# A change to a kernel

A Trainium2 kernel in raw Bass. Each change is traced through the code before it is run; then its result is given, and at the end why.

## The inputs

From the reference program:

~~~python
D_MODEL = 1024
BATCH = 1
SEQ = 512
DEPTH = 1
MEM_LEN = 256
SSM_WIDTH = 512
SSM_GROUP = 16
SSM_GROUPS = SSM_WIDTH // SSM_GROUP
SSM_STATE = 64
SSM_DT_MIN = 1e-3
SSM_DT_MAX = 1e-1
SSM_EIG_CLIP = -1e-4
N_HEADS = 16
N_KV_HEADS = 4
HEAD_DIM = 64
GQA_GROUP = N_HEADS // N_KV_HEADS
CMP_BLOCK = 32
CMP_STRIDE = 16
CMP_HIDDEN = 256
SLC_BLOCK = 64
SLC_TOP_N = 8
WINDOW = 512
Q_BLOCK = 64
SEL_BIG = 1e9
X_HEADS = 4
X_HEAD_DIM = D_MODEL // X_HEADS
D_FF = 256 * ((8 * D_MODEL + 3 * 256 - 1) // (3 * 256))
DEEPNORM_ALPHA = (2.0 * DEPTH) ** 0.25
DEEPNORM_BETA = (8.0 * DEPTH) ** -0.25
LN_EPS = 1e-5
Q_WIDTH = N_HEADS * HEAD_DIM
KV_WIDTH = 2 * N_KV_HEADS * HEAD_DIM
IN_SPLITS = (SSM_WIDTH, Q_WIDTH, KV_WIDTH, KV_WIDTH, KV_WIDTH, 3 * N_HEADS, 2 * D_MODEL)
IN_WIDTH = sum(IN_SPLITS)
kernel_name = "hybrid_s5_nsa_deepnorm_layer"
~~~

The reference program's inputs, by name, type and shape:

~~~text
x: float32 [1, 512, 1024]
mem: float32 [1, 256, 1024]
ln_emb_g: float32 [1024]
ln_emb_b: float32 [1024]
w_in: float32 [1, 1024, 5168]
ssm_a_re: float32 [1, 32, 64]
ssm_a_im: float32 [1, 32, 64]
ssm_b_re: float32 [1, 32, 64, 16]
ssm_b_im: float32 [1, 32, 64, 16]
ssm_c_re: float32 [1, 32, 16, 64]
ssm_c_im: float32 [1, 32, 16, 64]
ssm_d: float32 [1, 512]
ssm_log_dt: float32 [1, 32]
ssm_w_glu: float32 [1, 512, 512]
ssm_b_glu: float32 [1, 512]
ssm_w_out: float32 [1, 512, 1024]
cmp_pos: float32 [1, 2, 32, 64]
cmp_w1: float32 [1, 2, 2048, 256]
cmp_b1: float32 [1, 2, 256]
cmp_w2: float32 [1, 2, 256, 64]
nsa_w_out: float32 [1, 1024, 1024]
w_out: float32 [1, 1024, 1024]
ln1_g: float32 [1, 1024]
ln1_b: float32 [1, 1024]
xattn_w_q: float32 [1, 1024, 1024]
xattn_w_kv: float32 [1, 1024, 2048]
xattn_w_o: float32 [1, 1024, 1024]
ln2_g: float32 [1, 1024]
ln2_b: float32 [1, 1024]
ffn_w_in: float32 [1, 1024, 5632]
ffn_w_out: float32 [1, 2816, 1024]
ln3_g: float32 [1, 1024]
ln3_b: float32 [1, 1024]
~~~

## The kernel

This version passes the check below. Parts that the changes do not touch are left out, as marked.

~~~python
import math
from contextlib import ExitStack
import concourse.bass as bass
from concourse import mybir
ALU = mybir.AluOpType
ACT = mybir.ActivationFunctionType
AX = mybir.AxisListType
F32 = mybir.dt.float32
F32R = mybir.dt.float32r
P = 128
D = 1024
T = 512
KT = D // P
MEM = 256
NG, GC, NS = 32, 16, 64
NGP = NG // 2
CH = 8
NCH = T // CH
NH, NKV, HD = 16, 4, 64
NCMP = 31
DFF = 2816
KF = DFF // P
XH = 4
ALPHA = 2.0 ** 0.25
EPS = 1e-5
MASKED = -1e30
MAX_FLOOR = -1e25
SLOPES = [2.0 ** (-8.0 * (h + 1) / NH) for h in range(NH)]
TWO_PI = 2 * math.pi
PI_A = 6.28125
PI_B = 0.0019340515136719
PI_C = TWO_PI - PI_A - PI_B
ROUND = 1.5 * 2.0 ** 23
C_U, C_Q, C_KVC, C_KVS, C_KVW, C_GN, C_GM = 0, 512, 1536, 2048, 2560, 3072, 3120
STAGES = [("u", 4), ("kvc", 4), ("q", 8), ("k", 4), ("gmixa", 6), ("glu", 2), ("gmixb", 2), ("sso", 4), ("v", 4),
          ("gmixc", 8), ("nsa", 8), ("wx", 16),
          ("xv", 8), ("xq", 8), ("xo", 8), ("fin", 2 * KF), ("fout", KF)]
BLOCKS = {}
UNITS = 4 * NH * 2
SCORE_BANKS = (0, 1, 6)
XSCORE_BANKS, XTURN = (2, 3, 0, 1), 3
DELTA_BANK = (0, 5)
H0_BANKS, CT_BANKS = (2, 3, 4, 5, 0, 1, 6, 7), (1, 6)
TURN, PV = 8, 10
RING = 10
O_STEP = 11
TURN_BANKS = (2, 3, 7)
def unit(u):
    return 4 * (u // 16 % 2) + u % 16 // 4, u // 2 % 2, u % 2, 3 - u // 32
# ... lines 50 to 53 left out
NBLOCKS = _at
FOUR_FROM = BLOCKS["wx"] + 2
def build(nc, I, out):
    KB = 1024
    BASE = 16512
    RG = 72 * KB
    RX = 104 * KB
    RC = 202 * KB
    def at(name, shape, off, dt=F32):
        return nc.alloc_sbuf_tensor_at(name, shape, dt, offset=BASE + int(off))
# ... lines 64 to 70 left out
    G = at("G", [P, 2 * KT, T], RX)
# ... lines 72 to 75 left out
    ET = at("ET", [P, 2, 8, NGP], RC + 1536)
# ... lines 77 to 103 left out
    LP = at("LP", [P, 2, 8, NGP], RG + 24 * KB)
    LD = at("LD", [P, 2, 8, NGP], RG + 25 * KB)
    FP = at("FP", [P, 2, 8, NGP], RG + 26 * KB)
# ... lines 107 to 112 left out
    Cbd = at("Cbd", [P, 2, NGP, 2, GC], RX + 8 * KB)
# ... lines 114 to 116 left out
    H = at("H", [P, 2, NGP, NCH + 1], RX + 48 * KB)
    Ptmp = at("Ptmp", [P, NGP, CH, GC], RG + 4 * KB)
    skip = at("skip", [P, NG, GC], RG + 14 * KB)
    UT = at("UT", [P, NG, NCH], RX + 57 * KB)
    U1 = at("U1", [P, NG, 4, GC], RX + 57 * KB)
    Pw = at("Pw", [P, 2, NGP, CH, GC], RX + 65 * KB)
# ... lines 123 to 136 left out
    VA = at("VA", [P, 4, 512], RX + 32 * KB)
# ... lines 138 to 149 left out
    Vbd = at("Vbd", [P, NKV, 4, HD], RX + 88 * KB)
    PTc = [at(f"PTc{i}", [P, NKV, P], RX + (94, 96, 48, 50)[i] * KB) for i in range(4)]
# ... lines 152 to 173 left out
    row3 = [at(f"row3{i}", [P, D], RX + (64 + 4 * i) * KB) for i in range(2)]
    st3 = at("st3", [P, 4, 2, 6], RX + 72 * KB)
    mv3 = at("mv3", [P, 4, 2], RX + 72 * KB + 192)
    sd3 = at("sd3", [P, 4], RX + 72 * KB + 224)
    otok = [at(f"otok{i}", [P, D], (40 + 4 * i) * KB) for i in range(4)]
    ctx = ExitStack()
    with ctx:
        def sem(name):
            return ctx.enter_context(nc.semaphore(name))
        bank = [ctx.enter_context(nc.psum_tensor(f"bank{i}", [P, 512], F32)) for i in range(8)]
# ... lines 184 to 203 left out
        pw_ready, cbd_ready, o_ready = sem("pw_ready"), sem("cbd_ready"), sem("o_ready")
        m_built, m7_ready, m_moved, wst_turned, wst_ready = sem("m_built"), sem("m7_ready"), sem("m_moved"), sem("wst_turned"), sem("wst_ready")
# ... lines 206 to 236 left out
        half_ready, shift_ready, delta_sum, delta_ready, dsq_ready, ctr_ready = (
            sem("half_ready"), sem("shift_ready"), sem("delta_sum"), sem("delta_ready"), sem("dsq_ready"),
            sem("ctr_ready"))
        sg_ready, sf_ready, shi_ready, slo_ready, fout_done = (
            sem("sg_ready"), sem("sf_ready"), sem("shi_ready"), sem("slo_ready"), sem("fout_done"))
        alpha_ready, row3_landed = sem("alpha_ready"), sem("row3_landed")
        var3_ready, sd3_ready, rstd3_ready, norm3_done = (
            sem("var3_ready"), sem("sd3_ready"), sem("rstd3_ready"), sem("norm3_done"))
        out_ready, out_stored = [sem("out_ready0"), sem("out_ready1")], sem("out_stored")
        block = ctx.enter_context(nc.Block())
        w_in, wX = I["w_in"][0], {k: I[k][0] for k in (
            "ssm_w_glu", "ssm_w_out", "nsa_w_out", "w_out", "xattn_w_q", "xattn_w_kv", "xattn_w_o",
            "ffn_w_in", "ffn_w_out")}
        def rows(w):
            return w.rearrange("(k p) n -> p k n", p=P)
        TA = {"kvc": 2, "q": 6, "k": 14, "gmixa": 18, "gmixb": 24, "gmixc": 26}
        TA_END = 34
        TD = {"sso": 2, "nsa": 10, "wx": 18, "xq": 34, "xo": 42, "fout": 50}
        GM = {"gmixa": 0, "gmixb": 6, "gmixc": 8}
        def hi_of(c):
            return whi_late[c % 4] if c >= FOUR_FROM else whi[c % 2]
        def at_step(i, times, c):
            return c if i is None else i * times + c
        @block.sync
        def _(sp_):
            for a in range(4):
                sp_.dma_start(xtok[:, a, :], I["x"][0, a * P:(a + 1) * P, :]).then_inc(x_landed[a], 16)
            def load(c, i, dst, src):
                if i is not None or c >= 4:
                    sp_.wait_ge(w_used, at_step(i, 4, c - 3))
                for half in range(2):
                    sp_.dma_start(dst[half], src[half]).then_inc(w_landed[c % 4], 16)
            def by_k(c, src):
                nk = src.shape[1]
                dst = wraw[c % 4][:, :].rearrange("p (k n) -> p k n", k=nk)
                return [dst[:, 0:nk // 2], dst[:, nk // 2:nk]], [src[:, 0:nk // 2], src[:, nk // 2:nk]]
            def column_tile(c, i, w, c0):
                load(c, i, *by_k(c, rows(w)[:, :, bass.ds(c0, P)]))
            def row_tile(c, i, w, r0, c0):
                dst = [wraw[c % 4][:, 512 * e:512 * e + 512] for e in range(2)]
                load(c, i, dst, [w[bass.ds(r0, P), c0 + 512 * e:c0 + 512 * e + 512] for e in range(2)])
            def column_tiles(name, w, c0, tiles=None):
                b0 = BLOCKS[name]
                if tiles is None and dict(STAGES)[name] == 8:
                    with sp_.Fori(0, 2) as i:
                        for j in range(4):
                            column_tile(b0 + j, i, w, i * (4 * P) + (P * j + c0))
                else:
                    for t in tiles or range(dict(STAGES)[name]):
                        column_tile(b0 + t, None, w, P * t + c0)
            def row_tiles(name, w, c0):
                b0, count = BLOCKS[name], dict(STAGES)[name]
                with sp_.Fori(0, count // 4) as i:
                    for j in range(4):
                        row_tile(b0 + j, i, w, i * (4 * P) + P * j, c0)
                for t in range(count // 4 * 4, count):
                    row_tile(b0 + t, None, w, P * t, c0)
            def u_block(b):
                c = BLOCKS["u"] + b
                load(c, None, *by_k(c, rows(w_in)[:, 2 * b:2 * b + 2, C_U:C_U + 512]))
            u_block(0)
            sp_.dma_start(ldt[:, :], I["ssm_log_dt"][0].rearrange("(g q) -> g q", q=2)).then_inc(par_landed, 16)
            for i, name in enumerate(("ssm_a_re", "ssm_a_im")):
                sp_.dma_start(araw[i][:, :, :], I[name][0].rearrange("(g q) n -> g q n", q=2)).then_inc(par_landed, 16)
            u_block(1)
            for ri, name in enumerate(("ssm_c_re", "ssm_c_im")):
                for dup in range(2):
                    sp_.dma_start(Craw[:, ri, :, dup, :], I[name][0].rearrange("(t g) c n -> (g c) t n", t=4)).then_inc(
                        c_landed, 16)
            for ri, name in enumerate(("ssm_b_re", "ssm_b_im")):
                sp_.dma_start(Bt[:, ri], I[name][0].rearrange("(g q) n c -> (q n) g c", q=2)).then_inc(b_landed, 16)
            u_block(2)
            u_block(3)
            column_tiles("kvc", w_in, C_KVC)
            sp_.wait_ge(u1_ready, 4)
            for half in range(2):
                sp_.dma_start(U8[:, :, 4 * half:4 * half + 4, :], U1[half:P:2, :, :, :]).then_inc(u1_moved, 16)
            column_tiles("q", w_in, C_Q, tiles=(0, 1, 2, 3, 4, 5))
            sp_.wait_ge(m_zero, 1)
            sp_.wait_ge(m7_ready, 1)
            for j in range(CH - 1):
                sp_.dma_start(Mst[0:GC * (j + 1), j, :, :], Mst[GC * (7 - j):P, 7, :, :]).then_inc(m_moved, 16)
            column_tiles("q", w_in, C_Q, tiles=(6, 7))
            for t, v in enumerate((C_KVS, C_KVS + P, C_KVW, C_KVW + P)):
                column_tile(BLOCKS["k"] + t, None, w_in, v)
            column_tiles("gmixa", w_in, C_GM)
            for b in range(2):
                c = BLOCKS["glu"] + b
                load(c, None, *by_k(c, rows(wX["ssm_w_glu"])[:, 2 * b:2 * b + 2, :]))
            column_tiles("gmixb", w_in, C_GM + 6 * P)
            for b in range(4):
                c = BLOCKS["sso"] + b
                load(c, None, *by_k(c, rows(wX["ssm_w_out"])[:, :, 256 * b:256 * b + 256]))
            for b in range(4):
# ... lines 331 to 333 left out
                load(c, None, [dst[:, 0], dst[:, 1]], src)
            sp_.wait_ge(tile_dve, TD["sso"] + 8)
            for z in range(2):
                for e in range(2):
                    src = kvcT[64 * e:64 * e + 64, 2 * z:2 * z + 2, :]
                    dst = Xc[:, z, e:NKV:2, :]
                    sp_.dma_start(dst[0:64], src).then_inc(xc_landed, 16)
                    sp_.dma_start(dst[64:128, :, 0:T - 1], src[:, :, 1:T]).then_inc(xc_landed, 16)
            sp_.dma_start(wg[:, :, :], rows(w_in)[:, :, C_GN:C_GN + 3 * NH]).then_inc(wg_landed, 16)
            for e in range(2):
                for z in range(2):
                    sp_.dma_start(w2[:, z, :, HD * e:HD * e + HD], I["cmp_w2"][0, z].rearrange(
                        "(k p) d -> p k d", p=P)).then_inc(w2_landed, 16)
            column_tiles("gmixc", w_in, C_GM + 8 * P, tiles=(0, 1))
            sp_.wait_ge(xc_landed, 8 * 16)
            sp_.wait_ge(tile_act, TA["k"] + 4)
            for e in range(2):
                sp_.dma_start(kS[64 * e:64 * e + 64, :, :], kT[64 - 64 * e:128 - 64 * e, :, :]).then_inc(ks_landed, 16)
            column_tiles("gmixc", w_in, C_GM + 8 * P, tiles=(2, 3, 4, 5, 6, 7))
            column_tiles("nsa", wX["nsa_w_out"], 0)
# ... lines 354 to 356 left out
            row_tiles("xv", wX["xattn_w_kv"], D)
            column_tiles("xq", wX["xattn_w_q"], 0)
            column_tiles("xo", wX["xattn_w_o"], 0)
            with sp_.Fori(0, KF // 2) as i:
                for j in range(4):
                    column_tile(BLOCKS["fin"] + j, i, wX["ffn_w_in"], i * (2 * P) + (P * (j // 2) + DFF * (j % 2)))
            row_tiles("fout", wX["ffn_w_out"], 0)
            for a in range(4):
                for half in range(2):
                    sp_.wait_ge(out_ready[half], a + 1)
                    c = slice(512 * half, 512 * half + 512)
                    sp_.dma_start(out[0, a * P:(a + 1) * P, c], otok[a][:, c]).then_inc(out_stored, 16)
            sp_.wait_ge(out_stored, 8 * 16)
        @block.scalar
        def _(act):
            for r0, name in ((0, "ln_emb_g"), (8, "ln_emb_b"), (16, "ln1_g"), (24, "ln1_b"), (32, "ln2_g"),
                             (40, "ln2_b"), (48, "ln3_g"), (56, "ln3_b")):
                v = I[name] if name.startswith("ln_emb") else I[name][0]
                act.dma_start(vrows[r0:r0 + 8, :], v.rearrange("(k p) -> k p", p=P)).then_inc(vec_landed, 16)
            act.dma_start(vrows[64:68, :], I["ssm_b_glu"][0].rearrange("(k p) -> k p", p=P)).then_inc(vec_landed, 16)
            act.dma_start(vrows[68:72, :], I["cmp_b1"][0].rearrange("z (k p) -> (z k) p", p=P)).then_inc(vec_landed, 16)
            act.dma_start(dl[:, :], I["ssm_d"][0].rearrange("(g c) -> g c", c=GC)).then_inc(vec_landed, 16)
            act.dma_start(posl[:, :, :], I["cmp_pos"][0].rearrange("z (r q) d -> r z (q d)", q=2)).then_inc(
                vec_landed, 16)
            def split(c, i=None):
                act.wait_ge(w_landed[c % 4], at_step(i, 32, c // 4 * 32 + 32))
                if i is not None or c >= 2:
                    act.wait_ge(w_used, at_step(i, 4, c - 3 if c >= FOUR_FROM + 2 else c - 1))
                act.activation(hi_of(c)[:, :], wraw[c % 4][:, :], ACT.Copy).then_inc(w_hi_ready, 1)
            def split_ahead(name):
                b0 = BLOCKS[name] + 3
                with act.Fori(0, dict(STAGES)[name] // 4) as i:
                    for j in range(4):
                        split(b0 + j, i)
            def square(n, m):
                act.wait_ge(xc_ready, KT * (n - 1) + m + 1)
                if m >= 4:
                    act.wait_ge(ssum_ready, 5 * (n - 1) + max(m - 4, 1))
                act.activation(sq[m % 4][:, :], xc[:, m, :], ACT.Square).then_inc(sq_ready, 1)
            def delta_square(n):
                act.wait_ge(delta_ready, n)
                act.activation(hsum[:, :], bank[DELTA_BANK[n - 1]][:, :], ACT.Square).then_inc(dsq_ready, 1)
            def deviation(n):
                act.wait_ge(var_ready, n)
                act.activation(rstd[:, :], rstd[:, :], ACT.Sqrt).then_inc(sd_ready, 1)
            def o_hi(a, g):
                a.wait_ge(pv_done, 16 * (g + 1))
                a.activation(hHi[:, 4 * (g % 2):4 * (g % 2) + 4, (3 - g // 2) * P:(4 - g // 2) * P],
                             bank[4 + g % 2][:, :].rearrange("p (k n) -> p k n", k=4), ACT.Copy).then_inc(ohi_ready, 1)
            def xo_hi(a, h):
                for dt in range(2):
                    a.wait_ge(xo_done, 2 * h + dt + 1)
                    a.activation(xoHi[:, 2 * h + dt, :], bank[6 + dt][:, :], ACT.Copy).then_inc(xohi_ready, 1)
            def h_hi(a, n, m, col):
                a.wait_ge(nrm_ready, KT * (n - 1) + m + 1)
                a.activation(hHi[:, m, :], xc[:, m, :], ACT.Identity, scale=vecT[:, col + m:col + m + 1],
                             bias=vecT[:, col + 8 + m:col + 9 + m]).then_inc(hhi_ready, 1)
                a.activation(hF[:, m, :], xc[:, m, :], ACT.Identity, scale=vecT[:, col + m:col + m + 1],
                             bias=vecT[:, col + 8 + m:col + 9 + m]).then_inc(hf_ready, 1)
            def token_high(a):
                act.wait_ge(shift0_ready, a // 2 + 1)
                act.activation(xtok[:, a, 512:D], xtok[:, a, 512:D], ACT.Identity, scale=rinv[:, a:a + 1],
                               bias=shift0[:, a:a + 1]).then_inc(xn_high, 1)
# ... lines 420 to 440 left out
            for ri in range(2):
                act.wait_ge(ct_turned, ri + 1)
                for q in range(2):
                    last = act.activation(Ct[64 * q:64 * q + 64, ri, :, :], bank[CT_BANKS[ri]][:, :].rearrange(
# ... lines 445 to 452 left out
            def key_tile(name, t, row, scale=None):
                c = BLOCKS[name] + t
                split(c + 2)
                act.wait_ge(w_used, c + 1)
                if scale is None:
                    act.activation(kqT[:, row + t, :], bank[t % 2][:, :], ACT.Copy).then_inc(tile_act, 1)
                else:
                    act.activation(kqT[:, row + t, :], bank[t % 2][:, :], ACT.Identity, scale=scale).then_inc(tile_act, 1)
            def gate_tile(name, t):
                c = BLOCKS[name] + t
                split(c + 2)
                act.wait_ge(w_used, c + 1)
                act.activation(G[:, GM[name] + t, :], bank[t % 2][:, :], ACT.Sigmoid).then_inc(tile_act, 1)
# ... lines 466 to 528 left out
            def compressed_exp(qi):
                act.wait_ge(tc_ready, qi + 1)
                act.activation(Tc[qi % 2][:, :, :], Tc[qi % 2][:, :, :], ACT.Exp).then_inc(pc_ready, 1)
# ... lines 532 to 611 left out
            for i, name in enumerate(("ln3_g", "ln3_b")):
                act.dma_start(row3[i][:, :], I[name][0:1, :].to_broadcast([P, D])).then_inc(row3_landed, 16)
            b0 = BLOCKS["fin"]
            def gate_split(i, t):
                split(b0 + 2 * t + 3, i)
            def hidden_hi(i, t, which):
                act.wait_ge(sf_ready, i * 2 + (t + 3))
                act.activation(sHi[:, i * 2 + t, :], sF[which][:, :], ACT.Copy).then_inc(shi_ready, 1)
            def silu(i, t):
                split(b0 + 2 * t + 4, i)
                act.wait_ge(w_used, at_step(i, 4, b0 + 2 * t + 1))
                act.wait_ge(sf_ready, at_step(i, 2, t + 1))
                act.activation(sg[t][:, :], bank[2 * t][:, :], ACT.Silu).then_inc(sg_ready, 1)
# ... lines 625 to 635 left out
            for c in range(BLOCKS["fout"] + 3, NBLOCKS):
                split(c)
            def scale_row(a):
                act.wait_ge(rstd3_ready, a + 1)
                act.activation(otok[a][:, 0:512], otok[a][:, 0:512], ACT.Identity, scale=sd3[:, a:a + 1]).then_inc(
                    norm3_done, 1)
            for a in range(4):
                act.wait_ge(var3_ready, a + 1)
                act.activation(sd3[:, a:a + 1], sd3[:, a:a + 1], ACT.Sqrt).then_inc(sd3_ready, 1)
                if a >= 1:
                    scale_row(a - 1)
            scale_row(3)
        @block.gpsimd
        def _(pool):
            steps = [0]
            def link(ins):
                steps[0] += 1
                ins.then_inc(pool_step, 1)
                pool.wait_ge(pool_step, steps[0])
            link(pool.memset(ident[:, :], 0.0))
            pool.affine_select(out=ident[:, :], in_=ident[:, :], compare_op=ALU.not_equal, fill=1.0, base=0,
# ... lines 657 to 662 left out
            def lo(c, i=None):
                pool.wait_ge(w_hi_ready, at_step(i, 4, c + 1))
                pool.tensor_tensor(wlo[c % 4][:, :], wraw[c % 4][:, :], hi_of(c)[:, :].bitcast(F32),
                                   ALU.subtract).then_inc(w_lo_ready, 1)
            def lo_range(first, end):
                with pool.Fori(0, (end - first) // 4) as i:
                    for j in range(4):
                        lo(first + j, i)
                for c in range(end - (end - first) % 4, end):
                    lo(c)
            def h_lo(m, count):
                pool.wait_ge(hhi_ready, count + m + 1)
                if count:
                    pool.wait_ge(hf_ready, count - KT + m + 1)
                pool.tensor_tensor(hLo[:, m, :], hF[:, m, :], hHi[:, m, :].bitcast(F32), ALU.subtract).then_inc(
                    hlo_ready, 1)
# ... lines 679 to 703 left out
            lo_range(BLOCKS["nsa"] + 2, FOUR_FROM)
            lo_range(FOUR_FROM, BLOCKS["fin"])
            lo(BLOCKS["fin"])
            lo(BLOCKS["fin"] + 1)
            lo(BLOCKS["fin"] + 2)
            for m in range(KT):
                h_lo(m, 16)
            lo(BLOCKS["fin"] + 3)
            lo_range(BLOCKS["fin"] + 4, NBLOCKS)
            for a in range(4):
                pool.wait_ge(norm3_done, a + 1)
                pool.tensor_tensor(otok[a][:, 0:512], otok[a][:, 0:512], row3[1][:, 0:512], ALU.add).then_inc(
                    out_ready[0], 1)
        @block.vector
        def _(dve):
            steps = [0]
            def link(ins):
                steps[0] += 1
                ins.then_inc(dve_step, 1)
                dve.wait_ge(dve_step, steps[0])
            def tt(o, a, b, op):
                return dve.tensor_tensor(o, a, b, op)
# ... lines 726 to 733 left out
            dve.wait_ge(ident_ready, 1)
            dve.tensor_copy(rep16[:, :, :], ident[0:GC, None, 0:GC].to_broadcast([GC, 8, GC])).then_inc(rep_ready, 1)
            def token_stats(a):
                dve.wait_ge(x_landed[a], 16)
                for half in range(2):
                    last = dve.bn_stats(bnst[:, a, half, :], xtok[:, a, 512 * half:512 * half + 512])
                return last
            def pair_variance(pair):
                for a in (2 * pair, 2 * pair + 1):
                    last = dve.bn_aggr(bnmv[:, a, :], bnst[:, a, :, :])
                link(last)
                two = slice(2 * pair, 2 * pair + 2)
                dve.tensor_scalar(rinv[:, two], bnmv[:, two, 1], EPS, None, ALU.add).then_inc(var0_ready, 1)
            def pair_low(pair):
                two = slice(2 * pair, 2 * pair + 2)
                dve.wait_ge(sd0_ready, pair + 1)
                link(dve.reciprocal(rinv[:, two], rinv[:, two]))
                dve.scalar_tensor_tensor(out=shift0[:, two], in0=bnmv[:, two, 0], scalar=-1.0, in1=rinv[:, two],
                                         op0=ALU.mult, op1=ALU.mult).then_inc(shift0_ready, 1)
                for a in (2 * pair, 2 * pair + 1):
                    dve.tensor_scalar(xtok[:, a, 0:512], xtok[:, a, 0:512], bnmv[:, a, 0:1], rinv[:, a:a + 1],
                                      ALU.subtract, ALU.mult).then_inc(xn_low, 1)
# ... lines 756 to 804 left out
            def cmul(dst, d0, n, a, a0, y):
                x = [a[:, ri, a0:a0 + n, :] for ri in range(2)]
                y = [part[:, None, :].to_broadcast([P, n, NGP]) for part in y]
                tt(cm[0][:, 0:n, :], x[0], y[0], ALU.mult)
                tt(cm[1][:, 0:n, :], x[1], y[1], ALU.mult)
                tt(cm[2][:, 0:n, :], x[0], y[1], ALU.mult)
                link(tt(cm[3][:, 0:n, :], x[1], y[0], ALU.mult))
                tt(dst[:, 0, d0:d0 + n, :], cm[0][:, 0:n, :], cm[1][:, 0:n, :], ALU.subtract)
                link(tt(dst[:, 1, d0:d0 + n, :], cm[2][:, 0:n, :], cm[3][:, 0:n, :], ALU.add))
            def power(t, i):
                return t[:, 0, i, :], t[:, 1, i, :]
# ... lines 816 to 831 left out
            for q in range(2):
                rows_q = slice(64 * q, 64 * q + 64)
                dve.tensor_copy(Cbd[rows_q, 0, :, q, :], Ct[rows_q, 0, :, :])
                last = dve.tensor_scalar(Cbd[rows_q, 1, :, q, :], Ct[rows_q, 1, :, :], -1.0, None, ALU.mult)
            last.then_inc(cbd_ready, 1)
            dve.wait_ge(b_landed, 32)
            shape = [P, NGP, CH, GC]
# ... lines 839 to 860 left out
            def advance(c1, c0, n, e):
                def col(c):
                    return H[:, :, :, c:c + 8 * (n - 1) + 1:8]
                cur, prev = col(c1), col(c0)
                er = ET[:, 0, e, :][:, None, :, None].to_broadcast([P, 2, NGP, n])
                ei = ET[:, 1, e, :][:, :, None].to_broadcast([P, NGP, n])
                tt(st1[:, :, :, 0:n], prev, er, ALU.mult)
                tt(st2[:, 0, :, 0:n], prev[:, 1], ei, ALU.mult)
                link(tt(st2[:, 1, :, 0:n], prev[:, 0], ei, ALU.mult))
                link(tt(cur, cur, st1[:, :, :, 0:n], ALU.add))
                tt(cur[:, 0], cur[:, 0], st2[:, 0, :, 0:n], ALU.subtract)
                link(tt(cur[:, 1], cur[:, 1], st2[:, 1, :, 0:n], ALU.add))
            for i in range(1, 8):
                advance(1 + i, i, 8, 0)
                if i == 2:
                    dve.wait_ge(m_built, 1)
                    tt(Mst[:, 7, :, :], bank[6][:, :].rearrange("p (g c) -> p g c", g=NG), skip[:, :, :], ALU.add).then_inc(
                        m7_ready, 1)
            for s in range(1, 8):
                advance(8 * s + 8, 8 * s, 1, 7)
            after = [H[:, ri, :, 9:65].rearrange("p g (s i) -> p g s i", i=8)[:, :, :, 0:7] for ri in range(2)]
            start = [H[:, ri, :, 8:57:8][:, :, :, None].to_broadcast([P, NGP, 7, 7]) for ri in range(2)]
            decay = [ET[:, ri, 0:7, :].rearrange("p i g -> p g i")[:, :, None, :].to_broadcast([P, NGP, 7, 7]) for ri in range(2)]
            f = [t[:, :, :, :] for t in fix]
            for gp in range(0, NGP, 8):
                half = slice(gp, gp + 8)
                for t, (hr, er) in enumerate(((0, 0), (1, 1), (0, 1), (1, 0))):
                    last = tt(f[t][:, half], start[hr][:, half], decay[er][:, half], ALU.mult)
# ... lines 889 to 949 left out
            def o_lo(g):
                dve.wait_ge(ohi_ready, g + 1)
                dst = slice(4 * (g % 2), 4 * (g % 2) + 4), slice((3 - g // 2) * P, (4 - g // 2) * P)
                tt(hLo[:, dst[0], dst[1]], bank[4 + g % 2][:, :].rearrange("p (k n) -> p k n", k=4),
                   hHi[:, dst[0], dst[1]].bitcast(F32), ALU.subtract).then_inc(olo_ready, 1)
            def compressed_scores(qi):
                dve.wait_ge(cscore_done, qi + 1)
                if qi >= 2:
                    dve.wait_ge(cturned, qi - 1)
                t = Tc[qi % 2]
                link(tt(t[:, :, :], bank[6 + qi % 2][:, :].rearrange("p (h n) -> p h n", h=NH),
                        cdist[:, 3 - qi, None, :].to_broadcast([P, NH, 32]), ALU.add))
                link(dve.tensor_reduce(cmax[:, :], t[:, :, :], AX.X, ALU.max))
                link(dve.tensor_scalar(cmax[:, :], cmax[:, :], MAX_FLOOR, None, ALU.max))
                link(tt(t[:, :, :], t[:, :, :], cmax[:, :, None].to_broadcast([P, NH, 32]), ALU.subtract))
                tt(t[:, :, :], t[:, :, :], slope_row[:, :, None].to_broadcast([P, NH, 32]), ALU.mult).then_inc(tc_ready, 1)
            def compressed_sums(qi):
                dve.wait_ge(pc_ready, qi + 1)
                t = Tc[qi % 2]
                link(dve.tensor_reduce(wcmp[:, :], t[:, :, :], AX.X, ALU.add))
                link(dve.tensor_scalar(wcmp[:, :], wcmp[:, :], 1e-30, None, ALU.max))
                link(dve.reciprocal(wcmp[:, :], wcmp[:, :]))
                if qi == 0:
                    dve.wait_ge(gate_ready, 1)
                link(tt(wcmp[:, :], wcmp[:, :], gates[:, 3 - qi, 0:3 * NH:3], ALU.mult))
                tt(t[:, :, :], t[:, :, :], wcmp[:, :, None].to_broadcast([P, NH, 32]), ALU.mult).then_inc(csum_ready, 1)
            def compressed_copy(qi):
                dve.wait_ge(cturned, qi + 1)
                dve.tensor_copy(PTc[qi][:, :, :], bank[6 + qi % 2][:, :].rearrange("p (h n) -> p h n", h=NKV)).then_inc(
                    ptc_ready, 1)
            compressed_scores(0)
# ... lines 981 to 1033 left out
            def residual(n, t, c, after):
# ... lines 1035 to 1038 left out
                if t in (1, 2, 3):
                    dve.wait_ge(tile_dve, after)
                    if t >= 2:
                        dve.wait_ge(half_ready, three + t - 1)
                    tt(hsum[:, :], hsum[:, :] if t >= 2 else hF[:, 0, :], hF[:, t, :], ALU.add).then_inc(half_ready, 1)
                if t == 4:
                    dve.wait_ge(shift_ready, n)
# ... lines 1046 to 1050 left out
                if t >= 5:
                    dve.wait_ge(xc_ready, KT * (n - 1) + t + 1)
                    if t >= 6:
                        dve.wait_ge(delta_sum, three + t - 5)
                    tt(hsum[:, :], hsum[:, :] if t >= 6 else xc[:, 4, :], xc[:, t, :], ALU.add).then_inc(delta_sum, 1)
                for m in {5: (1, 2, 3), 6: (4, 5)}.get(t, ()):
                    dve.wait_ge(sq_ready, KT * (n - 1) + m + 1)
                    if m >= 2:
                        dve.wait_ge(ssum_ready, five + m - 1)
                    tt(ssum[:, :], ssum[:, :] if m >= 2 else sq[0][:, :], sq[m % 4][:, :], ALU.add).then_inc(ssum_ready, 1)
            def shifted(m):
                dve.scalar_tensor_tensor(out=xc[:, m, :], in0=bank[6][:, :], scalar=-2.0, in1=hF[:, m, :],
                                         op0=ALU.mult, op1=ALU.add).then_inc(xc_ready, 1)
            def normalize(n, between):
                def recentre(m):
                    tt(xc[:, m, :], xc[:, m, :], bank[DELTA_BANK[n - 1]][:, :], ALU.subtract).then_inc(ctr_ready, 1)
# ... lines 1067 to 1080 left out
            def stream_lo(m):
                dve.wait_ge(hf_ready, m + 1)
                dve.wait_ge(hhi_ready, KT + m + 1)
                tt(hLo[:, m, :], hF[:, m, :], hHi[:, m, :].bitcast(F32), ALU.subtract).then_inc(hlo_ready, 1)
# ... lines 1085 to 1103 left out
            def xo_lo(h):
                for dt in range(2):
                    dve.wait_ge(xohi_ready, 2 * h + dt + 1)
                    tt(xoLo[:, 2 * h + dt, :], bank[6 + dt][:, :], xoHi[:, 2 * h + dt, :].bitcast(F32),
                       ALU.subtract).then_inc(xolo_ready, 1)
            NX = 4 * XH
            for n in range(NX + XTURN + 1):
                if n < NX:
                    dve.wait_ge(xs_done, n + 1)
                    dve.tensor_reduce(xmax[:, n % 4:n % 4 + 1], bank[XSCORE_BANKS[n % 4]][:, 0:MEM], AX.X, ALU.max,
                                      negate=True).then_inc(xmax_ready, 1)
                a = n - 1
                if 0 <= a < NX:
# ... lines 1117 to 1145 left out
            for a in range(4):
                for half in range(2):
                    dve.wait_ge(fout_done, 2 * a + half + 1)
                    last = dve.bn_stats(st3[:, a, half, :], bank[2 * a + half][:, :])
                link(last)
                link(dve.bn_aggr(mv3[:, a, :], st3[:, a, :, :]))
                dve.tensor_scalar(sd3[:, a:a + 1], mv3[:, a, 1:2], EPS, None, ALU.add).then_inc(var3_ready, 1)
                for half in range(2):
                    c = slice(512 * half, 512 * half + 512)
                    last = dve.scalar_tensor_tensor(out=otok[a][:, c], in0=bank[2 * a + half][:, :], scalar=mv3[:, a, 0:1],
                                                    in1=row3[0][:, c], op0=ALU.subtract, op1=ALU.mult)
                link(last)
                dve.wait_ge(sd3_ready, a + 1)
                dve.reciprocal(sd3[:, a:a + 1], sd3[:, a:a + 1]).then_inc(rstd3_ready, 1)
                dve.wait_ge(rstd3_ready, a + 1)
                second = otok[a][:, 512:1024]
                dve.scalar_tensor_tensor(out=second, in0=second, scalar=sd3[:, a:a + 1], in1=row3[1][:, 512:1024],
                                         op0=ALU.mult, op1=ALU.add).then_inc(out_ready[1], 1)
        @block.tensor
        def _(pe):
            def mm(o, w, a, start, stop):
                return pe.matmul(o, w, a, start=start, stop=stop)
            def mm3(o, w_hi, w_lo, a_hi, a_lo, start, stop):
                mm(o, w_hi, a_hi, start, False)
                mm(o, w_hi, a_lo, False, False)
                return mm(o, w_lo, a_hi, False, stop)
            def dense_tile(c, bk, a_hi, a_lo, i=None, n=T, made=None):
                pe.wait_ge(w_lo_ready, at_step(i, 4, c + 1))
                for k in range(KT):
                    if made:
                        pe.wait_ge(*made(k))
                    w = slice(P * k, P * k + P)
                    last = mm3(bank[bk][:, 0:n], hi_of(c)[:, w], wlo[c % 4][:, w], a_hi[:, k, :], a_lo[:, k, :],
                               k == 0, k == KT - 1)
                last.then_inc(w_used, 1)
            def tile_stage(name, a_hi, a_lo, freed, base, n=T, made=None, after={}):
                b0, count = BLOCKS[name], dict(STAGES)[name]
                def tile(i, t):
                    pe.wait_ge(freed, at_step(i, 4, base + t - 1))
                    dense_tile(b0 + t, t % 2, a_hi, a_lo, i, n, made if t == 0 else None)
# ... lines 1186 to 1194 left out
            def front_tile(name, t):
                pe.wait_ge(tile_act, TA[name] + t - 1)
                dense_tile(BLOCKS[name] + t, t % 2, hHi, hLo)
            pe.wait_ge(ident_ready, 1)
            def turn_token(k, a):
                return pe.transpose(bank[H0_BANKS[k]][:, P * a:P * a + P], xtok[:, a, P * k:P * k + P], ident[:, :])
            for a in range(4):
# ... lines 1202 to 1208 left out
                for k in range(7):
                    pe.wait_ge(xn_low if k < 4 else xn_high, a + 1)
                    last = turn_token(k, a)
                    if a == 3:
# ... lines 1213 to 1217 left out
            def parameters():
                pe.wait_ge(hf0_ready, 5)
                pe.wait_ge(rep_ready, 1)
                mm(bank[0][:, 64:64 + NG], rep16[:, :, :].rearrange("p j c -> p (j c)"), dT[:, :], True, True)
                pe.wait_ge(par_landed, 48)
                pe.wait_ge(dt_ready, 1)
                for i in range(3):
                    last = pe.transpose(bank[0][:, NGP * i:NGP * i + NGP], araw[i][:, :, :].rearrange("g q n -> g (q n)"),
                                        ident[0:NGP, 0:NGP])
                last.then_inc(par_turned, 1)
            def turn_c():
                pe.wait_ge(c_landed, 64)
                pe.wait_ge(hf0_ready, 7)
                for ri in range(2):
                    for t in range(4):
                        last = pe.transpose(bank[CT_BANKS[ri]][:, P * t:P * t + P],
                                            Craw[:, ri, t, :, :].rearrange("p d n -> p (d n)"), ident[:, :])
                    last.then_inc(ct_turned, 1)
# ... lines 1236 to 1268 left out
            pe.wait_ge(pw_ready, 1)
            pe.wait_ge(ut_ready, 4)
            for j in range(8):
                if j >= 4:
                    pe.wait_ge(wst_ready, j - 3)
                for e in range(4):
                    src = Pw[:, j // 4, 4 * (j % 4) + e].rearrange("p j c -> p (j c)")
                    last = pe.transpose(bank[2 + j % 4][:, P * e:P * e + P], src, ident[:, :])
                last.then_inc(wst_turned, 1)
            pe.wait_ge(wst_ready, 8)
            for j in range(4):
                for gp in range(8 * (j % 2), 8 * (j % 2) + 8):
                    for q in range(2):
                        last = mm(bank[2 + j][64 * q:64 * q + 64, NCH * (gp % 8):NCH * (gp % 8) + NCH],
                                  Wst[:, j // 2, gp, 64 * q:64 * q + 64], UT[:, 2 * gp + q, :], True, True)
                last.then_inc(s_done, 1)
            pe.wait_ge(cbd_ready, 1)
            for gp in range(NGP):
                for ri in range(2):
                    last = mm(bank[6][:, 2 * GC * gp:2 * GC * gp + 2 * GC], Pw[:, ri, gp].rearrange("p j c -> p (j c)"),
                              Cbd[:, ri, gp, :, :], ri == 0, ri == 1)
            last.then_inc(m_built, 1)
            for t in range(2, 8):
                front_tile("q", t)
            for t in range(4):
                front_tile("k", t)
            for t in range(3):
                front_tile("gmixa", t)
            pe.wait_ge(h_loaded, 4)
            pe.wait_ge(scan_done, 1)
            pe.wait_ge(m_moved, 16 * (CH - 1))
            for q in range(4):
                if q >= 2:
                    pe.wait_ge(y_ready, 2 * (q - 1))
                def y_out(gp, e):
                    return bank[2 + 2 * (q % 2) + e][64 * e:64 * e + 64, P * (gp % 4):P * (gp % 4) + P]
                for gp in range(4 * q, 4 * q + 4):
# ... lines 1306 to 1337 left out
            for t in range(KT):
# ... lines 1339 to 1345 left out
                for k in range(4):
                    w = slice(256 * k + P * (t % 2), 256 * k + P * (t % 2) + P)
                    last = mm3(bank[t % 2][:, :], hi[:, w], lo[:, w], yHi[:, k, :], yLo[:, k, :], k == 0, k == 3)
                last.then_inc(w_used if t % 2 else sso_tile, 1)
            for b in range(4):
                hi, lo = whi[(BLOCKS["v"] + b) % 2], wlo[(BLOCKS["v"] + b) % 4]
# ... lines 1352 to 1396 left out
            def compressed_scores(qi):
                if qi >= 2:
                    pe.wait_ge(ptc_ready, qi - 1)
                for m in range(8):
                    last = mm(bank[6 + qi % 2][:, 64 * m:64 * m + 64], qT[:, m, P * (3 - qi):P * (3 - qi) + P],
                              kcT[:, m // 2, :, :], True, True)
                last.then_inc(cscore_done, 1)
            def compressed_turn(qi):
                pe.wait_ge(csum_ready, qi + 1)
                for kv in range(NKV):
                    last = pe.transpose(bank[6 + qi % 2][:, P * kv:P * kv + P], Tc[qi % 2][:, 4 * kv:4 * kv + 4, :].rearrange(
                        "p h n -> p (h n)"), ident[:, :])
                last.then_inc(cturned, 1)
# ... lines 1410 to 1428 left out
            for u in range(UNITS + PV):
                for v in (u, u + 1) if u < UNITS and u % 2 == 0 else ():
# ... lines 1431 to 1435 left out
                    mm(bank[SCORE_BANKS[v % 3]][:, 0:P * (qi + 1)], qT[half, m, P * qi:P * qi + P],
                       keys[half, 2 * br + kv // 2, 0:P * (qi + 1)], True, True).then_inc(score_done, 1)
                v = u - TURN
                if 0 <= v < UNITS:
# ... lines 1440 to 1443 left out
                    elif v >= 3:
                        pe.wait_ge(turned_dve if v % 2 else turned_act, (v - 3) // 2 + 1)
                    for kt in range(qi + 1):
                        last = pe.transpose(bank[TURN_BANKS[v % 3]][:, P * kt:P * kt + P], Sr[v % RING][:, P * kt:P * kt + P],
# ... lines 1448 to 1450 left out
                if 0 <= w < UNITS and w % 2 == 1:
                    m, br, _, qi = unit(w)
                    pe.wait_ge(turned_dve, w // 2 + 1)
                    pe.wait_ge(turned_act, w // 2 + 1)
                    c, vcol = P * (m % 4), 256 * br + HD * (m // 2)
                    if w % 16 == 1 and w > 32:
                        pe.wait_ge(ohi_ready, w // 16 - 1)
                        pe.wait_ge(olo_ready, w // 16 - 1)
                    if br == 0:
                        for e in range(2):
                            mm(bank[4 + w // 16 % 2][64 * e:64 * e + 64, c:c + P], Vbd[:, m // 2, (2 * m + e) % 4, :],
                               PTc[w // 32][:, m // 2, :], True, False)
                    for kt in range(qi + 1):
                        for e in range(2):
                            last = mm(bank[4 + w // 16 % 2][64 * e:64 * e + 64, c:c + P], VA[:, kt, vcol:vcol + HD],
                                      PTr[(w - 1 + e) % 4][:, P * kt:P * kt + P], False, br == 1 and kt == qi)
                    last.then_inc(pv_done, 2)
            tile_stage("nsa", hHi, hLo, tile_dve, TD["nsa"], made=lambda k: (olo_ready, 7 + k // 4))
            pe.wait_ge(mem_landed, 16)
            for j in range(4):
                for kk in range(2):
# ... lines 1472 to 1476 left out
            def shift(n):
                pe.wait_ge(pool_const, 1)
                pe.wait_ge(half_ready, 3 * n)
                mm(bank[6][:, :], mean_w[:, :], hsum[:, :], True, True).then_inc(shift_ready, 1)
            def variance(n):
                pe.wait_ge(ssum_ready, 5 * n)
                mm(bank[7][:, :], mean_w[:, :], ssum[:, :], True, False)
                pe.wait_ge(sq_ready, KT * (n - 1) + 7)
                mm(bank[7][:, :], mean_w[:, :], sq[2][:, :], False, False)
                pe.wait_ge(delta_sum, 3 * n)
                mm(bank[DELTA_BANK[n - 1]][:, :], mean_w[:, :], hsum[:, :], True, True).then_inc(delta_ready, 1)
                pe.wait_ge(sq_ready, KT * n)
                mm(bank[7][:, :], mean_w[:, :], sq[3][:, :], False, True).then_inc(var_done, 1)
            b0 = BLOCKS["wx"]
            for t in range(KT):
                pe.wait_ge(tile_dve, TD["wx"] + (2 * t - 3 if t >= 2 else t - 1))
                dense_tile(b0 + 2 * t, t % 2, mHi, mLo, made=(lambda k: (mlo_ready, k + 1)) if t == 0 else None)
                if t == 4:
# ... lines 1495 to 1516 left out
            NX = 4 * XH
            def xo_rows(t, ks):
                c = BLOCKS["xo"] + t
                pe.wait_ge(w_lo_ready, c + 1)
                for k in ks:
                    pe.wait_ge(xolo_ready, k + 1)
                    w = slice(P * k, P * k + P)
                    last = mm3(bank[t % 2][:, :], hi_of(c)[:, w], wlo[c % 4][:, w], xoHi[:, k, :], xoLo[:, k, :],
                               k == 0, k == KT - 1)
                if k == KT - 1:
                    last.then_inc(w_used, 1)
            def turn(c):
                pe.wait_ge(xp_ready, c + 1)
                if c >= 2:
                    pe.wait_ge(xpt_ready, c - 1)
                for kt in range(2):
                    last = pe.transpose(bank[4 + c % 2][:, P * kt:P * kt + P], xP[c % 4][:, P * kt:P * kt + P], ident[:, :])
                last.then_inc(xt_done, 1)
            def values(h):
                pe.wait_ge(xpt_ready, 4 * h + 4)
                if h >= 1:
                    pe.wait_ge(xohi_ready, 2 * h)
                    pe.wait_ge(xolo_ready, 2 * h)
                for dt in range(2):
                    for kt in range(2):
                        c0 = 256 * h + P * dt
                        last = mm(bank[6 + dt][:, :], vx[:, kt, c0:c0 + P], xPT[h % 2][:, kt, :], kt == 0, kt == 1)
                    last.then_inc(xo_done, 1)
# ... lines 1545 to 1577 left out
            def gate_up(i, t):
                pe.wait_ge(sf_ready, i * 2 + (t + 1))
                for s in range(2):
                    c = b0 + 2 * t + s
                    pe.wait_ge(w_lo_ready, i * 4 + (c + 1))
                    for k in range(KT):
                        w = slice(P * k, P * k + P)
                        last = mm3(bank[2 * t + s][:, :], hi_of(c)[:, w], wlo[c % 4][:, w], hHi[:, k, :], hLo[:, k, :],
                                   k == 0, k == KT - 1)
                    last.then_inc(w_used, 1)
# ... lines 1588 to 1605 left out
            for a in (2, 3, 0, 1):
                if a == 0:
                    pe.wait_ge(sf_ready, KF + 2)
                for half in range(2):
                    for m in range(4):
                        mm(bank[2 * a + half][:, P * m:P * m + P], hF[:, 4 * half + m, P * a:P * a + P], alpha_w[:, :],
                           m == 0, False)
            pe.wait_ge(slo_ready, KF)
            b0 = BLOCKS["fout"]
            def down(k, a, half, stop=False):
                c = b0 + k
                tok, w = slice(P * a, P * a + P), slice(512 * half, 512 * half + 512)
                return mm3(bank[2 * a + half][:, :], sHi[:, k, tok], sLo[:, k, tok], hi_of(c)[:, w], wlo[c % 4][:, w],
                           False, stop)
            for k in range(KF - 3):
                pe.wait_ge(w_lo_ready, b0 + k + 1)
                for a in range(4):
                    for half in range(2):
                        last = down(k, a, half)
                last.then_inc(w_used, 1)
            pe.wait_ge(w_lo_ready, NBLOCKS - 1)
            for a in range(4):
                for half in range(2):
                    down(KF - 3, a, half)
                    down(KF - 2, a, half)
                if a == 0:
                    pe.wait_ge(w_lo_ready, NBLOCKS)
                for half in range(2):
                    down(KF - 1, a, half, True).then_inc(fout_done, 1)
_INS = ['x', 'mem', 'ln_emb_g', 'ln_emb_b', 'w_in', 'ssm_a_re', 'ssm_a_im', 'ssm_b_re', 'ssm_b_im', 'ssm_c_re',
        'ssm_c_im', 'ssm_d', 'ssm_log_dt', 'ssm_w_glu', 'ssm_b_glu', 'ssm_w_out', 'cmp_pos', 'cmp_w1', 'cmp_b1',
        'cmp_w2', 'nsa_w_out', 'w_out', 'ln1_g', 'ln1_b', 'xattn_w_q', 'xattn_w_kv', 'xattn_w_o', 'ln2_g', 'ln2_b',
        'ffn_w_in', 'ffn_w_out', 'ln3_g', 'ln3_b']
def kernel(**inputs):
    import numpy as np
    import concourse.bacc as bacc
    from concourse.bass_utils import run_bass_kernel_spmd as run
    nc = bacc.Bacc("TRN2", target_bir_lowering=False, num_devices=1)
    arrays, tensors = {}, {}
    for name in _INS:
        a = np.ascontiguousarray(inputs[name])
        arrays[f"in_{name}"] = a
        tensors[name] = nc.dram_tensor(f"in_{name}", a.shape, mybir.dt.from_np(a.dtype), kind="ExternalInput").ap()
    out = nc.dram_tensor("out_0", (1, T, D), F32, kind="ExternalOutput").ap()
# ... lines 1650 to 1653 left out
~~~

## The check

Each version is built for the chip and then run in the instruction-level simulator with its race detector on. The run must end, and the outputs must be finite and agree with the reference within bounds. A version can fail by a data race, a semaphore race, a deadlock, NaN or inf, wrong values, a read of memory that it has not written, or a refusal by the build. The simulator fills memory that was never written with NaN and refuses most reads of bytes that still belong to an earlier tile. The race detector takes semaphore waits and drains, with what follows from them, as order. Queue order serves between TensorE's matmuls and transposes, except in the row-tile case below; on another engine it does not order a compute instruction's write after an earlier compute instruction's read, whatever the distance. It also counts as data races, when nothing orders them, two engines on one PSUM bank and 32-partition quadrant, reads included; two matmuls from different row tiles of one tiling mode into one bank and quadrant; and two Pool instructions in which different Q7 cores both read or both write the same 16 partitions, the cores being counted from each operand's start partition. A wait on an engine's compute instruction covers its earlier compute instructions. Most reads of SBUF or PSUM bytes last written under another tensor's name are refused, padding included.

## Change 1, to the kernel above

~~~diff
--- before.py
+++ after.py
@@ -243,6 +243,7 @@
         var3_ready, sd3_ready, rstd3_ready, norm3_done = (
             sem("var3_ready"), sem("sd3_ready"), sem("rstd3_ready"), sem("norm3_done"))
         out_ready, out_stored = [sem("out_ready0"), sem("out_ready1")], sem("out_stored")
+        out_last = sem("out_last")
         block = ctx.enter_context(nc.Block())
         w_in, wX = I["w_in"][0], {k: I[k][0] for k in (
             "ssm_w_glu", "ssm_w_out", "nsa_w_out", "w_out", "xattn_w_q", "xattn_w_kv", "xattn_w_o",
@@ -311,12 +312,11 @@
             sp_.wait_ge(u1_ready, 4)
             for half in range(2):
                 sp_.dma_start(U8[:, :, 4 * half:4 * half + 4, :], U1[half:P:2, :, :, :]).then_inc(u1_moved, 16)
-            column_tiles("q", w_in, C_Q, tiles=(0, 1, 2, 3, 4, 5))
+            column_tiles("q", w_in, C_Q, tiles=range(8))
             sp_.wait_ge(m_zero, 1)
             sp_.wait_ge(m7_ready, 1)
             for j in range(CH - 1):
                 sp_.dma_start(Mst[0:GC * (j + 1), j, :, :], Mst[GC * (7 - j):P, 7, :, :]).then_inc(m_moved, 16)
-            column_tiles("q", w_in, C_Q, tiles=(6, 7))
             for t, v in enumerate((C_KVS, C_KVS + P, C_KVW, C_KVW + P)):
                 column_tile(BLOCKS["k"] + t, None, w_in, v)
             column_tiles("gmixa", w_in, C_GM)
@@ -363,7 +363,10 @@
             row_tiles("fout", wX["ffn_w_out"], 0)
             for a in range(4):
                 for half in range(2):
-                    sp_.wait_ge(out_ready[half], a + 1)
+                    if a == 3 and half == 0:
+                        sp_.wait_ge(out_last, 1)
+                    else:
+                        sp_.wait_ge(out_ready[half], a + 1)
                     c = slice(512 * half, 512 * half + 512)
                     sp_.dma_start(out[0, a * P:(a + 1) * P, c], otok[a][:, c]).then_inc(out_stored, 16)
             sp_.wait_ge(out_stored, 8 * 16)
@@ -644,7 +647,6 @@
                 act.activation(sd3[:, a:a + 1], sd3[:, a:a + 1], ACT.Sqrt).then_inc(sd3_ready, 1)
                 if a >= 1:
                     scale_row(a - 1)
-            scale_row(3)
         @block.gpsimd
         def _(pool):
             steps = [0]
@@ -710,7 +712,7 @@
                 h_lo(m, 16)
             lo(BLOCKS["fin"] + 3)
             lo_range(BLOCKS["fin"] + 4, NBLOCKS)
-            for a in range(4):
+            for a in range(3):
                 pool.wait_ge(norm3_done, a + 1)
                 pool.tensor_tensor(otok[a][:, 0:512], otok[a][:, 0:512], row3[1][:, 0:512], ALU.add).then_inc(
                     out_ready[0], 1)
@@ -872,7 +874,7 @@
                 link(tt(cur[:, 1], cur[:, 1], st2[:, 1, :, 0:n], ALU.add))
             for i in range(1, 8):
                 advance(1 + i, i, 8, 0)
-                if i == 2:
+                if i == 5:
                     dve.wait_ge(m_built, 1)
                     tt(Mst[:, 7, :, :], bank[6][:, :].rearrange("p (g c) -> p g c", g=NG), skip[:, :, :], ALU.add).then_inc(
                         m7_ready, 1)
@@ -1158,9 +1160,11 @@
                 dve.wait_ge(sd3_ready, a + 1)
                 dve.reciprocal(sd3[:, a:a + 1], sd3[:, a:a + 1]).then_inc(rstd3_ready, 1)
                 dve.wait_ge(rstd3_ready, a + 1)
-                second = otok[a][:, 512:1024]
-                dve.scalar_tensor_tensor(out=second, in0=second, scalar=sd3[:, a:a + 1], in1=row3[1][:, 512:1024],
-                                         op0=ALU.mult, op1=ALU.add).then_inc(out_ready[1], 1)
+                for half in (1,) if a < 3 else (0, 1):
+                    c = slice(512 * half, 512 * half + 512)
+                    dve.scalar_tensor_tensor(out=otok[a][:, c], in0=otok[a][:, c], scalar=sd3[:, a:a + 1],
+                                             in1=row3[1][:, c], op0=ALU.mult, op1=ALU.add).then_inc(
+                        out_last if a == 3 and half == 0 else out_ready[half], 1)
         @block.tensor
         def _(pe):
             def mm(o, w, a, start, stop):
@@ -1275,6 +1279,14 @@
                     src = Pw[:, j // 4, 4 * (j % 4) + e].rearrange("p j c -> p (j c)")
                     last = pe.transpose(bank[2 + j % 4][:, P * e:P * e + P], src, ident[:, :])
                 last.then_inc(wst_turned, 1)
+            pe.wait_ge(cbd_ready, 1)
+            def last_step(g0):
+                for gp in range(g0, g0 + 4):
+                    for ri in range(2):
+                        last = mm(bank[6][:, 2 * GC * gp:2 * GC * gp + 2 * GC], Pw[:, ri, gp].rearrange("p j c -> p (j c)"),
+                                  Cbd[:, ri, gp, :, :], ri == 0, ri == 1)
+                return last
+            last_step(0)
             pe.wait_ge(wst_ready, 8)
             for j in range(4):
                 for gp in range(8 * (j % 2), 8 * (j % 2) + 8):
@@ -1282,14 +1294,12 @@
                         last = mm(bank[2 + j][64 * q:64 * q + 64, NCH * (gp % 8):NCH * (gp % 8) + NCH],
                                   Wst[:, j // 2, gp, 64 * q:64 * q + 64], UT[:, 2 * gp + q, :], True, True)
                 last.then_inc(s_done, 1)
-            pe.wait_ge(cbd_ready, 1)
-            for gp in range(NGP):
-                for ri in range(2):
-                    last = mm(bank[6][:, 2 * GC * gp:2 * GC * gp + 2 * GC], Pw[:, ri, gp].rearrange("p j c -> p (j c)"),
-                              Cbd[:, ri, gp, :, :], ri == 0, ri == 1)
-            last.then_inc(m_built, 1)
             for t in range(2, 8):
                 front_tile("q", t)
+                if t < 5:
+                    last = last_step(4 * t - 4)
+                if t == 4:
+                    last.then_inc(m_built, 1)
             for t in range(4):
                 front_tile("k", t)
             for t in range(3):
@@ -1457,9 +1467,9 @@
                         pe.wait_ge(ohi_ready, w // 16 - 1)
                         pe.wait_ge(olo_ready, w // 16 - 1)
                     if br == 0:
-                        for e in range(2):
-                            mm(bank[4 + w // 16 % 2][64 * e:64 * e + 64, c:c + P], Vbd[:, m // 2, (2 * m + e) % 4, :],
-                               PTc[w // 32][:, m // 2, :], True, False)
+                        mm(bank[4 + w // 16 % 2][:, c:c + P],
+                           Vbd[:, m // 2, 2 * m % 4:2 * m % 4 + 2, :].rearrange("p h d -> p (h d)"),
+                           PTc[w // 32][:, m // 2, :], True, False)
                     for kt in range(qi + 1):
                         for e in range(2):
                             last = mm(bank[4 + w // 16 % 2][64 * e:64 * e + 64, c:c + P], VA[:, kt, vcol:vcol + HD],
@@ -1624,7 +1634,7 @@
                         last = down(k, a, half)
                 last.then_inc(w_used, 1)
             pe.wait_ge(w_lo_ready, NBLOCKS - 1)
-            for a in range(4):
+            for a in range(3):
                 for half in range(2):
                     down(KF - 3, a, half)
                     down(KF - 2, a, half)
@@ -1632,6 +1642,10 @@
                     pe.wait_ge(w_lo_ready, NBLOCKS)
                 for half in range(2):
                     down(KF - 1, a, half, True).then_inc(fout_done, 1)
+            for half in range(2):
+                down(KF - 3, 3, half)
+                down(KF - 2, 3, half)
+                down(KF - 1, 3, half, True).then_inc(fout_done, 1)
 _INS = ['x', 'mem', 'ln_emb_g', 'ln_emb_b', 'w_in', 'ssm_a_re', 'ssm_a_im', 'ssm_b_re', 'ssm_b_im', 'ssm_c_re',
         'ssm_c_im', 'ssm_d', 'ssm_log_dt', 'ssm_w_glu', 'ssm_b_glu', 'ssm_w_out', 'cmp_pos', 'cmp_w1', 'cmp_b1',
         'cmp_w2', 'nsa_w_out', 'w_out', 'ln1_g', 'ln1_b', 'xattn_w_q', 'xattn_w_kv', 'xattn_w_o', 'ln2_g', 'ln2_b',
~~~

### Trace

1. The hunks, in order.
- New semaphore `out_last`.
- Sync: all eight `q` loads come before the `m_zero` and `m7_ready` waits and the `Mst` DMAs.
- Sync: the store of `otok[3]` half 0 waits `out_last`.
- ACT: `scale_row(3)` is gone. Pool: its adds cover a = 0..2.
- DVE: the `Mst[:, 7]` add moves from i == 2 to i == 5.
- DVE: for a = 3 both halves get the fused multiply-add.
- PE: the bank 6 product is cut into four `last_step` calls: before the S matmuls, then after q2, q3 and q4. `m_built` follows q4.
- PE: the two `Vbd` matmuls become one with 128 output partitions.
- PE: the last a = 3 down products run half by half.

2. `out_last`: one more semaphore. It has one increment (DVE, a = 3, half 0) and one wait for 1. The full semaphore list is partly left out, so the total cannot be formed; growth is one.

3. Weight numbering: u is 0..3, kvc 4..7, q 8..15, k 16..19. `load` waits `w_used >= c - 3`. q6 (c = 14) needs 11, which means blocks 0..10, through q2. q7 (c = 15) needs 12, through q3. Neither depends on `m7_ready`. The k0 load (c = 16) still follows the `m7_ready` wait.

4. Can the new order close a cycle? `m_built` now needs q4 (c = 12). q4 waits `tile_act >= 6 + 3 = 9`, so q0..q2 evacuated, and `w_lo_ready >= 13`. The load of c = 12 needs `w_used >= 9`, which is q0. None of these printed waits needs `m7_ready`. DVE stops at i == 5 until q4 is done, then adds, then Sync moves `Mst` and loads k. If q is evacuated by `key_tile`, ACT at q6 does `split(16)`, which needs the k0 load, hence `m7_ready`. By then PE has issued q4: q6 comes after it and q4 needs only q2's evacuation. No cycle is visible. The ACT and Pool lines around these tiles are left out.

5. Does `cbd_ready` now come before something it depends on? On DVE the `Cbd` copies end with `last.then_inc(cbd_ready, 1)` ahead of the `b_landed` wait and the `shape = [P, NGP, CH, GC]` work that belongs to `Pw`. PE has already waited `pw_ready`, so the earlier `cbd_ready` wait adds no circular need.

6. Is bank 6 free at `last_step(0)`? Its printed earlier user is `CT_BANKS[1]`, which ACT copies to `Ct`. DVE reads both halves of `Ct` to form `Cbd`, so `cbd_ready` follows those PSUM reads. `H0_BANKS[6]` was drained before, by `hf0_ready >= 7` in `turn_c`. PE lines 1236 to 1268 are left out; `ut_ready >= 4` is also waited before this point.

7. Accumulation bits in bank 6. Each gp issues ri = 0 with start and ri = 1 without, back to back. gp 0..3, then 4..7 (t = 2, `4 * 2 - 4`), 8..11 (t = 3), 12..15 (t = 4): all 16 covered once. The next gp's start clears bits over the bank, not data, as the Trainium skill's PSUM page says, and the previous gp's pair is already complete. The intervening matmuls use banks 2..5 and 0/1. The clear cannot spoil an open group.

8. `m_built` sits on the last matmul at t = 4. DVE's wait covers all of bank 6, since PE matmuls complete in program order per the TensorE page. DVE reads bank 6 while q5 to q7 write banks 1, 0, 1: different banks. Later bank 6 writers come after PE's `m_moved` wait, and m_moved follows `m7_ready`.

9. Lifetimes of `Pw` and `Cbd`, now read until q4. `Pw` is RX+65..81 KB and `Cbd` RX+8..12 KB. `G` rows 4 and 5 (gmixa) are RX+8..12 KB. They are written after `w_used` of blocks later than q4, which covers the `Cbd` reads. `row3` at RX+64..72 KB lands much later. DVE's scan scratch in `advance` was already in use at i = 1, 2 before the old wait. Where `kqT` sits is left out.

10. `skip`, RG+14..16 KB, is read by DVE later and no longer ahead of the q6/q7 loads. Could a q evacuation overwrite it? `LP` starts at RG+24 KB and twelve 2 KB `kqT` rows would fill RG..RG+24 KB; row 7 would then be exactly `skip`. In the old order q7's load followed `m7_ready`. In the new one, `key_tile` calls `split(c + 2)` before its activation; for q7 that is `split(17)`, which waits for k1 to land. Sync loads k1 after `sp_.wait_ge(m7_ready, 1)`. So the write would still follow the DVE read. The q evacuation calls themselves are left out, but the `scale` argument of `key_tile` fits them. DVE's own overwrites of scratch come after the linked instructions of `advance(7, 6, 8, 0)`. Not shown to fail.

11. Merged `Vbd` matmul. 2m % 4 is 0 or 2, so slots 2m%4 and 2m%4 + 1 equal the old `(2 * m + e) % 4`. m = 0: 0, 1; m = 3: 2, 3; m = 7: 2, 3. The slice [128, 2, 64] flattens contiguously to 128 columns. Output partition 64e + d receives slot e, as before. K stays 128, so there is no different row tile.

12. Its start clears bank 4 or 5 over four quadrants; the old pair cleared two each. It sets the bits in columns c..c+127, and the `VA` matmuls then accumulate into both halves. Within a group m runs br 0, then br 1 with stop, before the next m starts, so no open sum is cleared. The waits on `ohi_ready` and `olo_ready` stay ahead of it. Legal size: 128 × 128 weights, 128 fp32 output columns.

13. Tail on PE: a = 0..2 give `fout_done` 1..6; the a = 3 halves give 7 and 8. `NBLOCKS` was waited at a = 0. At 7, bank 6 is complete; DVE reads it while PE writes bank 7. No shared bank.

14. Tail on DVE, a = 3. The centred writes of both `otok[3]` halves precede `link(last)`. The reciprocal is waited through `rstd3_ready >= 4`. Half 0 reads `otok[3]`, `sd3[:, 3]` and `row3[1][:, 0:512]`, all SBUF. `row3[1]` lands whole in one DMA; its DVE wait is among unseen lines, but the same engine already read its other half. ACT and Pool no longer touch `otok[3]`, so nothing races.

15. Semaphore counts. `norm3_done` reaches 3 and Pool waits to 3. `out_ready[0]` reaches 3, with Sync waiting 1..3. `out_ready[1]` gets 4, and a = 3 half 1 waits 4. `out_stored` still totals 128.

16. Weighing. No printed line yields a failure. The riskiest access is DVE's later read of `skip` against the q7 evacuation, closed by `split(c + 2)` in `key_tile` behind the `m7_ready` wait in Sync, provided q uses that function. Next is `last_step` on bank 6, closed by the `cbd_ready` wait. The forecast is a pass, with the unseen placement of `kqT` as the remaining doubt.

Verdict before the run: it passes the check (chance of passing: 82 in 100).

### Result

The version passed the check. It also gave the right result on a Trainium2 chip.

## Why change 1 passed

A near version failed with a semaphore race:

~~~text
SemaphoreRace: DVE (I-4709) increments semaphore 248:out_ready0 from 3 to 4 and is not ordered after SP (I-846)'s wait for it >= 1, which can be met by Pool (I-2641) (incremented it to 1) and also by this update: on hardware the wait may pass after either.
~~~

From that version to this one:

~~~diff
--- before.py
+++ after.py
@@ -244,4 +244,5 @@
             sem("var3_ready"), sem("sd3_ready"), sem("rstd3_ready"), sem("norm3_done"))
         out_ready, out_stored = [sem("out_ready0"), sem("out_ready1")], sem("out_stored")
+        out_last = sem("out_last")
         block = ctx.enter_context(nc.Block())
         w_in, wX = I["w_in"][0], {k: I[k][0] for k in (
@@ -363,5 +364,8 @@
             for a in range(4):
                 for half in range(2):
-                    sp_.wait_ge(out_ready[half], a + 1)
+                    if a == 3 and half == 0:
+                        sp_.wait_ge(out_last, 1)
+                    else:
+                        sp_.wait_ge(out_ready[half], a + 1)
                     c = slice(512 * half, 512 * half + 512)
                     sp_.dma_start(out[0, a * P:(a + 1) * P, c], otok[a][:, c]).then_inc(out_stored, 16)
@@ -1160,5 +1164,6 @@
                     c = slice(512 * half, 512 * half + 512)
                     dve.scalar_tensor_tensor(out=otok[a][:, c], in0=otok[a][:, c], scalar=sd3[:, a:a + 1],
-                                             in1=row3[1][:, c], op0=ALU.mult, op1=ALU.add).then_inc(out_ready[half], 1)
+                                             in1=row3[1][:, c], op0=ALU.mult, op1=ALU.add).then_inc(
+                        out_last if a == 3 and half == 0 else out_ready[half], 1)
         @block.tensor
         def _(pe):
~~~

The place where this change could most easily have broken is the tail. For a = 3 the half 0 result is now finished by DVE, while Pool still finishes a = 0..2 and increments `out_ready[0]` for those. In the near version DVE's increment for a = 3, half 0 went to `out_ready[half]`, so `out_ready0` had two incrementing engines. The message names the pair: DVE's increment from 3 to 4 is not ordered after SP's wait for `>= 1`, which Pool's first add was meant to meet. Nothing makes DVE's fourth step wait until SP has passed its first wait or until Pool has made the increment that this wait counts, so the count SP sees need not be Pool's. The rule comes from the message: a wait that different unordered increments can meet is a semaphore race.

The line that keeps this version right is `out_last if a == 3 and half == 0 else out_ready[half]`, with `sp_.wait_ge(out_last, 1)` on the Sync side. `out_ready[0]` is then incremented by Pool alone, three times, and `out_last` by DVE alone, once. The store of `otok[3]` half 0 therefore waits on the instruction that wrote it.

The other moves hold as printed: `cbd_ready` precedes `last_step(0)`, each ri pair in bank 6 is issued back to back, and `m_built` follows gp 12..15.

The trace in hindsight. The forecast was right. Steps 2 and 15 decided it: `out_last` has one incrementer and one wait, and `out_ready[0]` reaches 3 with waits 1..3. Step 15 counted but did not say that sharing `out_ready[0]` between Pool and DVE was the danger, and step 16 ranked `skip` and bank 6 above it. Recounted: q4 is c = 12, its load needs `w_used` 9; `fout_done` reaches 8; `out_stored` 8 × 16 = 128. Steps 4, 6, 9 and 10 rested partly on left-out lines (`tile_act` users, PE before the scan, placement of `kqT`, the q evacuation). The pass settles for the simulator that none of them raced or deadlocked, and the chip run gave the right result.

To carry over. When one engine takes over the last item of a stream that another engine signals, check that each semaphore still has a single incrementing engine, or that each increment a wait does not count is ordered after that wait or after the increments it counts; a right final count is not enough.
